# A change to a kernel

A Trainium2 kernel in raw Bass. Each change is traced through the code before it is run; then its result is given, and at the end why.

## The inputs

From the reference program:

~~~python
D_MODEL = 1024
BATCH = 1
SEQ = 1024
DEPTH = 2
DEC_BATCH = 8
DEC_SEQ = 1
PAST_LEN = 256
PAGE_SIZE = 128
HEAD_DIM = 64
A_HEADS = (D_MODEL // 2) // HEAD_DIM
A_WIDTH = A_HEADS * HEAD_DIM
IDX_HEADS = 8
IDX_DIM = 64
TOPK_MAX = 256
Q_BLOCK = 128
B_GDIM = 64
B_GROUPS = (D_MODEL // 2) // B_GDIM
B_WIDTH = B_GROUPS * B_GDIM
CHUNK = 128
C_HDIM = 64
C_HEADS = D_MODEL // C_HDIM
DECAY_LORA = 64
AAA_LORA = 64
MV_LORA = 32
N_EVEN = (DEPTH + 1) // 2
N_ODD = DEPTH // 2
N_VRES = max(N_ODD - 1, 0)
ALPHA = (2 * DEPTH) ** 0.25
BETA = (8 * DEPTH) ** -0.25
LN_EPS = 1e-5
GN_EPS = 64e-5
EVEN_SIZES = (A_WIDTH, A_WIDTH, A_WIDTH, IDX_HEADS * IDX_DIM, IDX_DIM, IDX_HEADS, A_WIDTH, B_WIDTH, B_WIDTH, B_WIDTH)
EVEN_IN = sum(EVEN_SIZES)
EVEN_SPLIT = tuple(sum(EVEN_SIZES[: i + 1]) for i in range(len(EVEN_SIZES) - 1))
kernel_name = "dsa_gmlp_rwkv7_deepnorm_hybrid_step"
F32 = jnp.float32
~~~

The reference program's inputs, by name, type and shape:

~~~text
x_prompt: float32 [1, 1024, 1024]
x_sample: float32 [8, 1, 1024]
cache_k: float32 [1, 20, 128, 8, 64]
cache_v: float32 [1, 20, 128, 8, 64]
cache_idx_k: float32 [1, 20, 128, 64]
state_wkv: float32 [1, 8, 16, 64, 64]
state_shift: float32 [1, 8, 1024]
page_table: int32 [8, 2]
ln_g: float32 [2, 1024]
ln_b: float32 [2, 1024]
e_w_in: float32 [1, 1024, 4168]
e_w_out: float32 [1, 1024, 1024]
b_ws: float32 [1, 8, 128, 128]
b_bs: float32 [1, 8, 128]
b_ln_g: float32 [1, 512]
b_ln_b: float32 [1, 512]
c_mu: float32 [1, 6, 1024]
c_w_in: float32 [1, 4, 1024, 1024]
c_w0: float32 [1, 1024]
c_w1: float32 [1, 1024, 64]
c_w2: float32 [1, 64, 1024]
c_a0: float32 [1, 1024]
c_a1: float32 [1, 1024, 64]
c_a2: float32 [1, 64, 1024]
c_v0: float32 [0, 1024]
c_v1: float32 [0, 1024, 32]
c_v2: float32 [0, 32, 1024]
c_kk: float32 [1, 1024]
c_ka: float32 [1, 1024]
c_rk: float32 [1, 16, 64]
c_lnx_g: float32 [1, 1024]
c_lnx_b: float32 [1, 1024]
c_w_out: float32 [1, 1024, 1024]
~~~

## The kernel

This version passes the check below. Parts that the changes do not touch are left out, as marked.

~~~python
from contextlib import ExitStack, contextmanager
import numpy as np
import concourse.bass as bass
from concourse import mybir
F32 = mybir.dt.float32
BF16 = mybir.dt.bfloat16
I32 = mybir.dt.int32
ALU = mybir.AluOpType
ACT = mybir.ActivationFunctionType
AX = mybir.AxisListType
P = 128
D = 1024
KD = D // P
T = 1024
# ... lines 15 to 25 left out
EVEN_IN = COL_GB + AW
# ... lines 27 to 30 left out
    def __init__(self, eng, sem, first=0):
        self.eng, self.sem, self.n = eng, sem, first
# ... lines 33 to 57 left out
    def sem(name):
        mine.append(nc.alloc_semaphore(prefix + name))
        return mine[-1]
# ... lines 61 to 72 left out
def phase_even_in(nc, g, xT):
    with ExitStack() as c:
        sb = lambda n, s, d=F32: c.enter_context(nc.sbuf_tensor(n, s, d))
        sem = phase_semaphores(nc, c, "")
# ... lines 77 to 146 left out
        def evacuate(eng, copy, done, parity):
            for n, (si, t) in enumerate(order):
# ... lines 149 to 154 left out
                copy(stage[0:rows(t), n % NB, 0:cw], ps[n % NB][0:rows(t), 0:cw]).then_inc(done, 1)
# ... lines 156 to 165 left out
        def _(act):
            evacuate(act, nc.scalar.copy, ev_a, 1)
# ... lines 168 to 182 left out
def phase_sample_scores(nc, g, xT, score_s, lrow, room):
    with ExitStack() as c:
        sb = lambda n, s, d=F32: c.enter_context(nc.sbuf_tensor(n, s, d))
        sem = phase_semaphores(nc, c, "")
# ... lines 187 to 254 left out
        def _(dve):
# ... lines 256 to 260 left out
            link(nc.vector.tensor_tensor(heads(qi_s[:]), heads(qi_s[:]), ki_s[:].unsqueeze(1).broadcast_to([DB, H, HD]), ALU.mult))
# ... lines 262 to 269 left out
            for b in range(DB):
                link(nc.vector.tensor_tensor(prod[:].rearrange("p g (h d) -> p g h d", h=H),
                                             ic[:, b].unsqueeze(2).broadcast_to([P, 2, H, HD]),
                                             heads(qib[:, b]).unsqueeze(1).broadcast_to([P, 2, H, HD]), ALU.mult))
# ... lines 274 to 276 left out
            link(nc.vector.tensor_tensor(ix[:], ix[:], wib[:].unsqueeze(2).broadcast_to([P, DB, 2, H]), ALU.mult))
            nc.vector.tensor_reduce(sc[:], ix[:], AX.X, ALU.add).then_inc(scored, 1)
            for b in range(DB):
                link(nc.vector.tensor_tensor(prod[:], kc[:, b], qb[:, b].unsqueeze(1).broadcast_to([P, 2, AW]), ALU.mult))
# ... lines 281 to 312 left out
        def _(act):
            act.dma_start(w[:], g["e_w_in"][:, COL_GA:COL_GA + AW].rearrange("(k p) n -> p k n", p=P)).then_inc(w_in, 16)
            for t in range(NT + 1):
# ... lines 316 to 322 left out
                nc.scalar.copy(stage[:, t % 4, 0:m], ps_ga[t % 3][:, 0:m]).then_inc(ga_read, 1)
# ... lines 324 to 328 left out
def phase_index(nc, g, xT, qT, kT, score, score_s):
    with ExitStack() as c:
        sb = lambda n, s, d=F32: c.enter_context(nc.sbuf_tensor(n, s, d))
        sem = phase_semaphores(nc, c, "")
# ... lines 333 to 467 left out
        def _(act):
            n = 0
            for kind, m in groups:
                act.wait_ge(pe_done, n + 1)
                if kind == "ki":
                    for h in range(2):
                        r = slice(h * HD, (h + 1) * HD)
                        ins = nc.scalar.copy(kiT[r, h, m * AW:(m + 1) * AW], ps[n % NB][r])
# ... lines 476 to 478 left out
                nc.scalar.copy(blocks(kind, m)[1], ps[n % NB][:]).then_inc(act_done, 1)
# ... lines 480 to 490 left out
            for q, (s, t) in enumerate(rest):
# ... lines 492 to 495 left out
                if is_gate[s]:
# ... lines 497 to 500 left out
                    nc.scalar.copy(stage[:, q % 4, 0:m], ps[n % NB][:, 0:m]).then_inc(act_done, 1)
                else:
                    nc.scalar.copy(stage[:, q % 4, 0:m], ps[n % NB][:, 0:m]).then_inc(act_done, 1)
# ... lines 504 to 560 left out
def phase_attend(nc, g, qT, kT, score):
    with ExitStack() as c:
        sb = lambda n, s, d=F32: c.enter_context(nc.sbuf_tensor(n, s, d))
        sem = phase_semaphores(nc, c, "")
# ... lines 565 to 579 left out
        ps_s = [c.enter_context(nc.psum_tensor(f"at_pss{i}", [P, T], F32)) for i in range(2)]
        ps_t = [c.enter_context(nc.psum_tensor(f"at_pst{i}", [P, AW], F32)) for i in range(2)]
        ps_o = [c.enter_context(nc.psum_tensor(f"at_pso{i}", [P, AW], F32)) for i in range(2)]
# ... lines 583 to 621 left out
        def _(pe):
# ... lines 623 to 635 left out
            def attend_values(u):
# ... lines 637 to 641 left out
                for n in groups_of(u):
                    _, k0, m = tg[n]
                    pe.wait_ge(ev, n + 1)
                    for j in range(m):
                        last = nc.tensor.matmul(ps_o[i % 2][:, h * HD:(h + 1) * HD], pT[:, n % 4, j * P:(j + 1) * P],
                                                v[:, k0 + j, h * HD:(h + 1) * HD], start=(k0 + j == 0), stop=(k0 + j == i))
                    last.then_inc(pv, 1)
            for u, (i, h) in enumerate(units):
# ... lines 650 to 653 left out
                for s0, w in pieces(keys_of(i)):
                    last = nc.tensor.matmul(ps_s[u % 2][:, s0:s0 + w], qT[:, h // 2, i * P:(i + 1) * P], kz[:, h, s0:s0 + w],
# ... lines 656 to 665 left out
        def _(act):
# ... lines 667 to 674 left out
            for h in range(0, H, 2):
                nc.scalar.copy(kz[0:HD, h], kT[0:HD, h // 2]).then_inc(kz_a, 1)
# ... lines 677 to 685 left out
        def _(dve):
            link = Chain(dve, link_v)
            def finish(i):
# ... lines 689 to 695 left out
                link(nc.vector.tensor_tensor(o[:, i % 2].rearrange("p (h d) -> p h d", h=H),
                                             ps_o[i % 2][:].rearrange("p (h d) -> p h d", h=H),
                                             rden[:, a:b].unsqueeze(2).broadcast_to([P, H, HD]), ALU.mult))
# ... lines 699 to 708 left out
            for u, (i, h) in enumerate(units):
# ... lines 710 to 714 left out
                nc.vector.tensor_tensor_reduce(s[:, u % 2, 0:n], ps_s[u % 2][:, 0:n], bias[:, u % 2, 0:n], 1.0, -HUGE,
# ... lines 716 to 724 left out
class SampleAttend:
    def __init__(self, nc, g, score_s, lrow, sb, sem, ident, ps, ps_back):
# ... lines 727 to 734 left out
        self.ps_p, self.ps_v, self.ps_o = ps[:, 0:2 * H * DB], ps[:, 2 * H * DB:2 * H * DB + DB * 8], ps_back
# ... lines 736 to 754 left out
    def logits(self, dve):
# ... lines 756 to 759 left out
        link(nc.vector.tensor_tensor(lrow[:], lrow[:], self.score_s[0:DB, 0:SKEYS].unsqueeze(1).broadcast_to([DB, H, SKEYS]), ALU.add))
        link(nc.vector.tensor_reduce(mx[:], lrow[:], AX.X, ALU.max))
        nc.vector.tensor_tensor(lrow[:], lrow[:], mx[:].unsqueeze(2).broadcast_to([DB, H, SKEYS]), ALU.subtract).then_inc(self.shifted, 1)
    def shares(self, dve):
# ... lines 764 to 767 left out
        nc.vector.tensor_tensor(lrow[:], lrow[:], den[:].unsqueeze(2).broadcast_to([DB, H, SKEYS]), ALU.mult).then_inc(self.probs, 1)
    def own_value(self, dve):
# ... lines 770 to 773 left out
        self.link(nc.vector.tensor_tensor(self.vp[:].rearrange("p (h d) -> p h d", h=H), self.v_s[:].rearrange("p (h d) -> p h d", h=H),
                                          self.lrow[:, :, PAST:PAST + 1].broadcast_to([DB, H, HD]), ALU.mult))
# ... lines 776 to 782 left out
    def gate(self, dve, out):
        dve.wait_ge(self.back, 1)
        self.link(self.nc.vector.tensor_tensor(out, self.ps_o[0:DB, :], self.vp[:], ALU.add))
# ... lines 786 to 803 left out
    def turn_back(self, pe):
        pe.wait_ge(self.oT_d, 1)
        for ct in range(4):
            last = self.nc.tensor.transpose(self.ps_o[0:DB, ct * P:(ct + 1) * P], self.oT[:, ct, :], self.ident[:])
# ... lines 808 to 811 left out
def phase_gate_out(nc, g, score_s, lrow, x_of):
    with ExitStack() as c:
        sb = lambda n, s, d=F32: c.enter_context(nc.sbuf_tensor(f"go_{n}", s, d))
        sem = phase_semaphores(nc, c, "go_")
# ... lines 816 to 833 left out
        ps_s = c.enter_context(nc.psum_tensor("go_pss", [P, AW], F32))
# ... lines 835 to 839 left out
        tr, srcT_d, mm, y_d, link_v, var_d, rstd_d = (sem(n) for n in ("tr", "srcT_d", "mm", "y_d", "link", "var_d", "rstd_d"))
        stored, bv_out = [sem(f"stored{i}") for i in range(2)], sem("bv_out")
        side = SampleAttend(nc, g, score_s, lrow, sb, sem, ident, ps_s, ps_x)
# ... lines 843 to 970 left out
        def _(act):
            for s in range(NT + 4):
# ... lines 973 to 980 left out
                if 1 <= s <= LAST + 1:
                    t = s - 1
                    m = rows(t)
                    for half in range(2):
# ... lines 985 to 987 left out
                        nc.scalar.copy(srcT[:, t % 2, half * 4:half * 4 + 4, 0:m],
# ... lines 989 to 995 left out
        def _(pool):
            nc.gpsimd.memset(nhalf[:], -0.5).then_inc(half_d, 1)
            pool.wait_ge(half_d, 1)
            for s in range(NT + 4):
# ... lines 1000 to 1008 left out
                if s >= 3:
                    t = s - 3
                    m, k = rows(t), t % 2
                    pool.wait_ge(var_d, t + 1)
                    nc.gpsimd.tensor_tensor(rstd[0:m, k:k + 1], veps[0:m, k:k + 1], nhalf[0:m], ALU.pow).then_inc(rstd_d, 1)
        @block.vector
        def _(dve):
# ... lines 1016 to 1029 left out
            def gate(t):
# ... lines 1031 to 1035 left out
                if t < LAST:
                    dve.wait_ge(mix, t + 1)
                    link(nc.vector.tensor_tensor(hd(o), hd(ps_x[:]), bs[:].unsqueeze(2).broadcast_to([P, H, HD]), ALU.add))
                else:
                    dve.wait_ge(vn_d, t + 1)
                    link(nc.vector.tensor_tensor(hd(o), hd(vn[0:m, k]), w00[:].unsqueeze(2).broadcast_to([DB, H, HD]), ALU.mult))
                    link(nc.vector.tensor_tensor(hd(o), hd(o), b00[:].unsqueeze(2).broadcast_to([DB, H, HD]), ALU.add))
                nc.vector.tensor_tensor(o, o, sg[0:m, k], ALU.mult).then_inc(gated, 1)
            def finish(t):
# ... lines 1045 to 1056 left out
                nc.vector.tensor_scalar(veps[0:m, k:k + 1], mv[0:m, 1:2], LN_EPS, None, ALU.add).then_inc(var_d, 1)
# ... lines 1058 to 1087 left out
def phase_out(nc, name, ident_d, src_d, w_d, residual_of, gain_d, bias_d, dests_of, beside):
    with ExitStack() as c:
        sb = lambda n, s, d=F32: c.enter_context(nc.sbuf_tensor(f"{name}_{n}", s, d))
        sem = phase_semaphores(nc, c, f"{name}_")
# ... lines 1092 to 1105 left out
        tr, srcT_d, mm, y_d, link_v, var_d, rstd_d, link_p = (sem(n) for n in ("tr", "srcT_d", "mm", "y_d", "link", "var", "rstd_d", "linkp"))
# ... lines 1107 to 1172 left out
        def _(act):
# ... lines 1174 to 1178 left out
            for n in range(2 * (NT + 1)):
# ... lines 1180 to 1186 left out
                nc.scalar.copy(srcT[:, t % 2, hf * 4:hf * 4 + 4, 0:m],
                               ps_t[n % 4][:].rearrange("p (j n) -> p j n", j=4)[:, :, 0:m]).then_inc(srcT_d, 1)
        @block.gpsimd
        def _(pool):
            nc.gpsimd.memset(nhalf[:], -0.5).then_inc(link_p, 1)
            pool.wait_ge(link_p, 1)
            for t in tiles:
                m, k = rows(t), t % 2
                side.gpsimd(pool, t)
                pool.wait_ge(var_d, t + 1)
                nc.gpsimd.tensor_tensor(rstd[0:m, k:k + 1], veps[0:m, k:k + 1], nhalf[0:m], ALU.pow).then_inc(rstd_d, 1)
        @block.vector
        def _(dve):
            link = Chain(dve, link_v)
            total = [0, 0]
            for t in tiles:
# ... lines 1203 to 1216 left out
                nc.vector.tensor_scalar(veps[0:m, k:k + 1], mv[0:m, 1:2], LN_EPS, None, ALU.add).then_inc(var_d, 1)
                dve.wait_ge(rstd_d, t + 1)
                link(nc.vector.tensor_scalar(y[0:m, k], y[0:m, k], mv[0:m, 0:1], rstd[0:m, k:k + 1], ALU.subtract, ALU.mult))
# ... lines 1220 to 1225 left out
CL = 64
PAIRS = D // P
CHUNKS = T // CL
# ... lines 1229 to 1232 left out
QP = PAIRS // 2
PC = QP * CHUNKS
# ... lines 1235 to 1239 left out
def phase_rwkv_in(nc, g, smp, pcs):
    with ExitStack() as c:
        sb = lambda n, s, d=F32: c.enter_context(nc.sbuf_tensor(f"ri_{n}", s, d))
        sem = phase_semaphores(nc, c, "ri_")
# ... lines 1244 to 1261 left out
        cs, ep, sq, nrm, kkn, tk, b_ = (one(18 + i) for i in range(7))
# ... lines 1263 to 1270 left out
        after = xT[:].rearrange("p k t -> p (k t)")
# ... lines 1272 to 1284 left out
        r_ev, k_ev, sq_d, ep_d, em_d, ex_d, nrm_d, M_ev = (sem(n) for n in ("r_ev", "k_ev", "sq_d", "ep_d", "em_d", "ex_d", "nrm_d", "M_ev"))
# ... lines 1286 to 1312 left out
        def _(sp):
# ... lines 1314 to 1345 left out
            for h in range(2):
                sp.dma_start(g["Tt"][h, BLK:CL, :, 0:BLK], none[:].unsqueeze(1).broadcast_to([BLK, PAIRS * CHUNKS, BLK])).then_inc(none_out, 16)
# ... lines 1348 to 1357 left out
            for x in range(ITEMS + 3):
# ... lines 1359 to 1377 left out
                if x >= 3:
# ... lines 1379 to 1382 left out
                    sp.dma_start(g["M"][ct * CHUNKS + c0:ct * CHUNKS + c0 + n // CL].rearrange("c q t -> q c t"),
# ... lines 1384 to 1499 left out
        def _(pe):
# ... lines 1501 to 1540 left out
            for x in range(ITEMS + 2):
# ... lines 1542 to 1555 left out
                if 0 <= y < ITEMS:
                    pe.wait_ge(sq_d, y + 1)
                    pe.wait_ge(nrm_d, y) if y else pe.wait_ge(lo_ev, 2 * (ITEMS - 1))
                    wd = PIECES[item(y)[1]][1]
                    nc.tensor.matmul(ps_n[:, 0:wd], same[:], sq[:, 0:wd], start=True, stop=True).then_inc(n_mm, 1)
                if x < ITEMS:
# ... lines 1562 to 1565 left out
                    if x >= 2:
                        pe.wait_ge(sq_d, x - 1)
# ... lines 1568 to 1606 left out
            for i in range(2 * NVG):
# ... lines 1608 to 1619 left out
                if i < 4:
                    pe.wait_ge(r_ev, ITEMS)
                    pe.wait_ge(sq_d, ITEMS)
# ... lines 1623 to 1639 left out
        def _(act):
# ... lines 1641 to 1660 left out
            for x in range(ITEMS + 2):
                ct, q = item(x)
                y, z, p = x - 1, x - 2, x % 2
                if x < ITEMS:
# ... lines 1665 to 1680 left out
                    nc.scalar.copy(r_sb[:, p, 0:wd], ps_r[p][:, 0:wd]).then_inc(r_ev, 1)
                if 0 <= y < ITEMS:
# ... lines 1683 to 1686 left out
                    nc.scalar.activation(nrm[:, 0:wd], ps_n[:, 0:wd], ACT.Sqrt).then_inc(nrm_d, 1)
                if x < ITEMS:
# ... lines 1689 to 1696 left out
                    nc.scalar.copy(k_sb[:, p, 0:wd], ps_k[p][:, 0:wd]).then_inc(k_ev, 1)
                    nc.scalar.activation(sq[:, 0:wd], ps_k[p][:, 0:wd], ACT.Square, scale=cols[:, 2, ct:ct + 1]).then_inc(sq_d, 1)
                if z >= 0:
# ... lines 1700 to 1703 left out
                    nc.scalar.copy(Mst[:, z % 2, 0:n], ps_M[:, 0:n]).then_inc(M_ev, 1)
# ... lines 1705 to 1708 left out
            nc.scalar.copy(bon[:].rearrange("p t h -> p (t h)"), ps_b[:, 0:NT * 2 * PAIRS]).then_inc(bon_d, 1)
            def turned(bt):
# ... lines 1711 to 1713 left out
                nc.scalar.copy(Dt[:], Db[:, 0].rearrange("p i k -> p k i")).then_inc(Dt_d, 1)
            def corner(bt):
                for r in range(4):
# ... lines 1717 to 1719 left out
                    for h in range(2):
                        hi = slice(h * CL + BLK, (h + 1) * CL)
                        nc.scalar.copy(P2[hi, cc], ps[4][hi, :].rearrange("p (c t) -> p c t", t=BLK)).then_inc(t_ev, 1)
                    act.wait_ge(t_mm, 2 * n + 2)
                    for h in range(2):
                        lo = slice(h * CL, h * CL + BLK)
                        nc.scalar.copy(P1[lo, cc], ps[5][lo, :].rearrange("p (c t) -> p c t", t=BLK)).then_inc(t_ev, 1)
            act.wait_ge(b_d, ITEMS)
            act.wait_ge(smp_d, 5 * PAIRS)
            for i in range(2 * NVG):
# ... lines 1730 to 1739 left out
                if j == 0:
                    if i >= 4:
                        act.wait_ge(v_out[i % 4], 16 * stores_before(i, i % 4))
                    if t < NT:
                        nc.scalar.copy(permuted(vst[:, i % 4]), natural(ps[i % 4][:])).then_inc(v_ev, 1)
                    else:
                        nc.scalar.copy(vst[:, i % 4, 0:P], ps[i % 4][:, 0:P]).then_inc(v_ev, 1)
# ... lines 1747 to 1757 left out
        def _(pool):
            def step(ins, s, value):
                ins.then_inc(s, 1)
                pool.wait_ge(s, value)
            nc.gpsimd.memset(xT[:, :, 0:1], 0.0).then_inc(zero_d, 1)
            nc.gpsimd.memset(none[:], 0.0).then_inc(zero_d, 1)
            for x in range(ITEMS + 1):
# ... lines 1765 to 1768 left out
                if x < ITEMS:
# ... lines 1770 to 1773 left out
                    step(nc.gpsimd.tensor_tensor(ex[:, p, 0:n], cs[:, 0:n], ea[:, x % 3, 0, 0:n], ALU.subtract), csx_d, x + 1)
                    pool.wait_ge(ep_d, x + 1)
                    c0 = PIECES[q][0] // CL
                    step(nc.gpsimd.tensor_copy(pcs[:, ct, c0:c0 + n // CL], ep[:, 0:n].rearrange("p (c t) -> p c t", t=CL)[:, :, CL - 1]), pc_d, x + 1)
# ... lines 1778 to 1794 left out
            for i, (a, t) in enumerate(tiles):
# ... lines 1796 to 1799 left out
                bh = bon[:, t].rearrange("q (p o) -> q o p", o=2)[:, :, a * QP:(a + 1) * QP].unsqueeze(3).broadcast_to([P, 2, QP, CL])
# ... lines 1801 to 1808 left out
        def _(dve):
            def step(ins, s, value):
                ins.then_inc(s, 1)
                dve.wait_ge(s, value)
            def shift(n, q):
# ... lines 1814 to 1825 left out
                if q == 2:
                    step(nc.vector.tensor_tensor(tS[:], dS[:], mu[:, MIX[n]].unsqueeze(2).broadcast_to([P, KD, DB]), ALU.mult), smix, 2 * n + 1)
# ... lines 1828 to 1838 left out
            step(nc.vector.tensor_tensor(dS[:], prv[:], xs[:], ALU.subtract), ready, 1)
# ... lines 1840 to 1880 left out
                    dve.wait_ge(k2_d, y + 1)
                    step(nc.vector.tensor_tensor(K[:, p, 0:n], tk[:, 0:n], em[:, p, 0:n], ALU.mult), K_d, y + 1)
                    dve.wait_ge(b_d, y + 1)
                    step(nc.vector.tensor_tensor(B[:, p, 0:n], b_[:, 0:n], em[:, p, 0:n], ALU.mult), B_d, y + 1)
                    if y >= 2:
                        dve.wait_ge(b_mm, y - 1)
                    step(nc.vector.scalar_tensor_tensor(prod[:, p, 0:n], r_sb[:, p, 0:n], rk, tk[:, 0:n], ALU.mult, ALU.mult), prod_d, y + 1)
                if x >= ITEMS - 2:
                    shift(4, x - ITEMS + 2)
                    shift(5, x - ITEMS + 2)
            def invert(bt):
                dve.wait_ge(nb_in, 64 * (bt + 1))
                if bt:
                    dve.wait_ge(D_out, 80 * bt)
                at = bt * SUB
                step(nc.vector.memset(Db[:], 0.0), sub_v, at + 1)
                step(nc.vector.memset(Db[:].rearrange("p b s t -> p b (s t)")[:, :, 0:BLK * BLK:BLK + 1], 1.0), sub_v, at + 2)
                for i, j in enumerate(range(BLK - 1, 0, -1)):
                    m = BLK - j
                    tm = tmp[:, 0:2 * j * m].rearrange("p (b s t) -> p b s t", b=2, s=j)
                    step(nc.vector.tensor_tensor(tm, Nb[:, :, 0:j, j:j + 1].broadcast_to([P, 2, j, m]),
                                                 Db[:, :, j:j + 1, j:BLK].broadcast_to([P, 2, j, m]), ALU.mult), sub_v, at + 2 * i + 3)
                    step(nc.vector.tensor_tensor(Db[:, :, 0:j, j:BLK], Db[:, :, 0:j, j:BLK], tm, ALU.add), sub_v, at + 2 * i + 4)
            invert(0)
            invert(1)
            dve.wait_ge(xm_d, mixed[(5, 2)])
            dve.wait_ge(lnx_in, 64)
            for i, (a, t) in enumerate(tiles):
                m = AW if t < NT else P
                n = i - i // (NT + 1)
                dve.wait_ge(sig_d, i + 1)
                if i >= 2 and tiles[i - 2][1] < NT:
                    dve.wait_ge(Gg_d, i - 2 - (i - 2) // (NT + 1) + 1)
                elif i >= 2:
                    dve.wait_ge(shift_out, 32 + 64)
                pv = natural(ps[(NVG + i) % 4][:]) if t < NT else ps[(NVG + i) % 4][:, 0:m]
                view = permuted if t < NT else (lambda ap: ap[:, 0:m])
                step(nc.vector.tensor_tensor(view(silu[:, i % 2]), view(sig[:, i % 2]), pv, ALU.mult), silu_d, i + 1)
                if t == NT:
                    continue
                lb = lnx[:, 1].rearrange("q (o n) -> q o n", o=2)[:, :, a * QP * CL:(a + 1) * QP * CL]
                o2 = lambda ap: ap.rearrange("q (o n) -> q o n", o=2)
                dve.wait_ge(vb_d, n + 1)
                step(nc.vector.tensor_tensor(o2(Ab[:, n % 2]), o2(Ab[:, n % 2]), lb, ALU.add), vl_d, n + 1)
                step(nc.vector.tensor_tensor(Ab[:, n % 2], Ab[:, n % 2], silu[:, i % 2], ALU.mult), Ab_d, n + 1)
GN_EPS = 64e-5
GROUPS = 2
QUADS = CHUNKS // QP
BLOCKS = GROUPS * QUADS
HOPS = BLOCKS * QP
DEEP = 3
SETS = 8
AHEAD = 6
def phase_wkv(nc, g, pcs):
    with ExitStack() as c:
        sb = lambda n, s, d=F32: c.enter_context(nc.sbuf_tensor(f"wk_{n}", s, d))
        sem = phase_semaphores(nc, c, "wk_")
        eye, mb = sb("eye", [P, CL]), sb("mb", [P, 2, CL])
        DRA = sb("DRA", [P, 3, DEEP, QP, QP, CL])
        Bt, Kt = sb("B", [P, 2, QP, QP, CL]), sb("K", [P, 2, QP, QP, CL])
        Tt = sb("T", [P, DEEP, QP, QP, CL])
        VU = sb("VU", [P, DEEP, QP, 2, QP, CL])
        KB, rr = sb("KB", [P, 2, QP, QP, 2, CL]), sb("rr", [P, 2, QP, QP, 2, CL])
# ... lines 1944 to 1949 stand in the diff
        xu = c.enter_context(nc.psum_tensor("wk_xu", [P, 2, AW], F32))
        ps_x, ps_u = (xu[:, :, i * P:(i + 1) * P].rearrange("p q (i d) -> p q i d", i=2) for i in range(2))
        os = [c.enter_context(nc.psum_tensor(f"wk_os{i}", [P, 2, QP, CL], F32)) for i in range(2)]
        ps_o, ps_s = [b[:, 0] for b in os], [b[:, 1] for b in os]
        ps_i = [c.enter_context(nc.psum_tensor(f"wk_i{i}", [P, 2, AW], F32)) for i in range(2)]
        c_in, bk_in = sem("c_in"), [sem(f"bk_in{i}") for i in range(2)]
        ra_in, t_in, v_in, g_in = ([sem(f"{n}{i}") for i in range(3)] for n in ("ra_in", "t_in", "v_in", "g_in"))
# ... lines 1957 to 1963 stand in the diff
        def place(j):
            m, r = divmod(j, SETS)
            return m, r % QP, 2 * (r // QP)
        def sets_at(cc):
            return [j for j in (AHEAD + 2 * cc, AHEAD + 2 * cc + 1) if j < SETS * BLOCKS]
        @block.sync
        def _(sp):
            def by_channel(name, m):
                gr, qd = divmod(m, QUADS)
                return g[name].rearrange("(p q) t -> q p t", q=P)[:, gr * QP:(gr + 1) * QP, qd * QP * CL:(qd + 1) * QP * CL].rearrange("q p (c t) -> q p c t", t=CL)
            def by_token(name, h, m):
                gr, qd = divmod(m, QUADS)
                k = (h * PAIRS + gr * QP) * CL
                return g[name][qd * QP * CL:(qd + 1) * QP * CL, k:k + QP * CL].rearrange("(c t) n -> t c n", t=CL)
            def load_bk(m):
                if m >= 2:
                    sp.wait_ge(i_mm, SETS * (m - 1))
                for name, buf in (("B", Bt), ("K", Kt)):
                    sp.dma_start(buf[:, m % 2], by_channel(name, m)).then_inc(bk_in[m % 2], 16)
            def load_ra(m):
                if m >= DEEP:
                    sp.wait_ge(o_mm, QP * (m - DEEP + 1))
                for i, name in ((1, "R"), (2, "A")):
                    sp.dma_start(DRA[:, i, m % DEEP], by_channel(name, m)).then_inc(ra_in[m % DEEP], 16)
            def load_tv(m):
                gr, qd = divmod(m, QUADS)
                if m >= DEEP:
                    sp.wait_ge(o_mm, QP * (m - DEEP + 1))
                for h in range(2):
                    t4 = g["Tt"][h].rearrange("s (p c) t -> s p (c t)", p=PAIRS)
                    for q in range(2):
                        p0 = gr * QP + 2 * q
                        sp.dma_start(Tt[half(h ^ q), m % DEEP, 2 * q:2 * q + 2].rearrange("s p c t -> s p (c t)"),
                                     t4[:, p0:p0 + 2, qd * QP * CL:(qd + 1) * QP * CL]).then_inc(t_in[m % DEEP], 16)
                    sp.dma_start(VU[half(1 - h), m % DEEP, :, h].rearrange("t c p d -> t c (p d)"), by_token("v", h, m)).then_inc(v_in[m % DEEP], 16)
            def load_g(m):
                if m >= 2:
                    sp.wait_ge(z_d, m - 1)
                for name, buf in (("Gg", Gg), ("Ab", Ab)):
                    for h in range(2):
                        sp.dma_start(buf[half(h), m % 2].rearrange("t c p d -> t c (p d)"), by_token(name, h, m)).then_inc(g_in[m % 2], 16)
            def store(m):
                sp.wait_ge(z_d, m + 1)
                for h in range(2):
                    sp.dma_start(by_token("gated", h, m), z[half(h), m % 2].rearrange("t c p d -> t c (p d)")).then_inc(z_out[m % 2], 16)
                if m % QUADS == QUADS - 1:
                    gr = m // QUADS
                    sp.wait_ge(fin_d, gr + 1)
                    for h in range(2):
                        sp.dma_start(g["p_wkv"].rearrange("(p h) v k -> h v p k", h=2)[h, :, gr * QP:(gr + 1) * QP], fin[half(h), gr]).then_inc(fin_out, 16)
            load_bk(0)
            load_ra(0)
            sp.dma_start(mb[:], g["c_mb"]).then_inc(c_in, 16)
            for h in range(2):
                sp.dma_start(eye[half(h)], g["c_ident"][half(h), half(h)]).then_inc(c_in, 16)
            load_tv(0)
            load_bk(1)
            load_ra(1)
            load_tv(1)
            load_g(0)
            for m in range(BLOCKS):
                if m + 2 < BLOCKS:
                    load_bk(m + 2)
                    load_ra(m + 2)
                    load_tv(m + 2)
                if m:
                    store(m - 1)
                if m + 1 < BLOCKS:
                    load_g(m + 1)
            store(BLOCKS - 1)
            sp.wait_ge(fin_out, 32 * GROUPS)
            for i in range(2):
                sp.wait_ge(z_out[i], 16 * 2 * BLOCKS // 2)
        @block.tensor
        def _(pe):
            def mm(out, lhsT, rhs, start, stop):
                return nc.tensor.matmul(out, lhsT, rhs, start=start, stop=stop, skip_group_check=True)
            def chunk_products(j):
                m, p, k0 = place(j)
                if j % SETS == 0:
                    pe.wait_ge(bk_in[m % 2], 32 * (m // 2 + 1))
                    pe.wait_ge(ra_in[m % DEEP], 32 * (m // DEEP + 1))
                    pe.wait_ge(dec_d, m + 1)
                if j >= 2:
                    pe.wait_ge(i_kb, j - 1)
                    pe.wait_ge(i_r, 3 * (j - 1))
                for e in range(2):
                    k = k0 + e
                    for h in range(2):
                        mm(ps_i[j % 2][half(h), h, e * 192:e * 192 + 2 * CL], Bt[half(h), m % 2, p, k], DRA[half(h), 0:2, m % DEEP, p, k], True, True)
                    for h in range(2):
                        last = mm(ps_i[j % 2][half(1 - h), h, e * 192:(e + 1) * 192], Kt[half(h), m % 2, p, k], DRA[half(h), :, m % DEEP, p, k], True, True)
                last.then_inc(i_mm, 1)
            def over(fn):
                for i in range(2):
                    for q in range(2):
                        for h in range(2):
                            last = fn(q, i, h, 2 * q + i)
                return last
            pe.wait_ge(c_in, 48)
            for j in range(AHEAD):
                chunk_products(j)
            for cc in range(HOPS):
                n, k = divmod(cc, QP)
                b2, b3, st = n % 2, n % DEEP, cc % 2
                fill = sets_at(cc)
                if k in (0, 2):
                    ready = SETS * n + 4 + 2 * k
                    pe.wait_ge(i_kb, ready)
                    pe.wait_ge(i_r, 3 * ready)
                if k == 0:
                    pe.wait_ge(v_in[b3], 32 * (n // DEEP + 1))
                    if n % QUADS == 0:
                        pe.wait_ge(state_zero, n // QUADS + 1)
                if cc:
# ... lines 2079 to 2085 stand in the diff
                        p = 2 * q + i
                        for h in range(2):
                            last = mm(ps_x[half(h ^ q), q, i], DRA[half(h), 2, b3, p, k], S[half(h), st, p], False, True)
                        if i == 1:
                            last.then_inc(x_mm[q], 1)
                if cc >= 2:
                    pe.wait_ge(O_d, cc - 1)
                over(lambda q, i, h, p: mm(ps_o[st][half(h), p], DRA[half(h), 1, b3, p, k], S[half(h), st, p], p == 0, False)).then_inc(rs_mm, 1)
                if fill:
                    chunk_products(fill[0])
                if k == 0:
                    pe.wait_ge(t_in[b3], 64 * (n // DEEP + 1))
                pe.wait_ge(X_d, 2 * cc + 2)
                over(lambda q, i, h, p: mm(ps_u[half(h), q, i], Tt[half(h ^ q), b3, p, k], X[half(h ^ q), q, i], False, True)).then_inc(u_mm, 1)
                if fill:
                    chunk_products(fill[1])
                pe.wait_ge(U_d, 2 * cc + 2)
                if cc:
                    pe.wait_ge(O_d, cc)
                over(lambda q, i, h, p: mm(ps_s[1 - st][half(h), p], KB[:, b2, p, k, h], VU[:, b3, k, h, p], p == 0, True)).then_inc(s_mm, 1)
                pe.wait_ge(rs_mm, cc + 1)
# ... lines 2107 to 2113 stand in the diff
        def _(act):
            def keep_kb(j):
                m, p, k0 = place(j)
                act.wait_ge(i_mm, j + 1)
                if m >= 2:
# ... lines 2119 to 2124 stand in the diff
                n, k = divmod(cc, QP)
                for q in range(2):
                    act.wait_ge(x_mm[q], cc + 1)
                    nc.scalar.copy(X[:, q], ps_x[:, q]).then_inc(X_d, 1)
# ... lines 2129 to 2157 stand in the diff
        def _(pool):
            def step(ins, s, value):
                ins.then_inc(s, 1)
                pool.wait_ge(s, value)
            def decays(m):
                gr, qd = divmod(m, QUADS)
                if m >= DEEP:
                    pool.wait_ge(i_mm, SETS * (m - DEEP + 1))
                nc.gpsimd.tensor_tensor(DRA[:, 0, m % DEEP], eye[:].unsqueeze(1).unsqueeze(1).broadcast_to([P, QP, QP, CL]),
                                        pcs[:, gr * QP:(gr + 1) * QP, qd * QP:(qd + 1) * QP].unsqueeze(3).broadcast_to([P, QP, QP, CL]), ALU.mult).then_inc(dec_d, 1)
            pool.wait_ge(c_in, 48)
            for m in range(DEEP):
                decays(m)
            for n in range(BLOCKS):
                pool.wait_ge(mean_d, 2 * n + 2)
                step(nc.gpsimd.tensor_tensor(flat(O[:, n % 2]), flat(O[:, n % 2]), per(0), ALU.subtract), xc_d, n + 1)
                if n + DEEP < BLOCKS:
                    decays(n + DEEP)
                pool.wait_ge(yn_d, n + 1)
                pool.wait_ge(g_in[n % 2], 64 * (n // 2 + 1))
                step(nc.gpsimd.tensor_tensor(z[:, n % 2], z[:, n % 2], Gg[:, n % 2], ALU.mult), yg_d, n + 1)
                step(nc.gpsimd.tensor_tensor(z[:, n % 2], z[:, n % 2], Ab[:, n % 2], ALU.add), z_d, n + 1)
        @block.vector
        def _(dve):
            def step(ins, s, value):
                ins.then_inc(s, 1)
                dve.wait_ge(s, value)
            def keep_r(j):
                m, p, k0 = place(j)
                dve.wait_ge(i_kb, j + 1)
                if m >= 2:
                    dve.wait_ge(o_mm, QP * (m - 1))
                v4 = ps_i[j % 2][:, :, 0:384].rearrange("q h (k t) -> q h k t", k=2)
                nc.vector.tensor_tensor(rr[:, m % 2, p, k0:k0 + 2].rearrange("q k h t -> q h k t"), v4[:, :, :, CL:2 * CL],
                                        mb[:, 1].unsqueeze(1).unsqueeze(1).broadcast_to([P, 2, 2, CL]), ALU.mult).then_inc(i_r, 1)
                for h in range(2):
                    x = half(1 - h)
                    nc.vector.tensor_tensor(ak[x, m % 2, p, k0:k0 + 2], v4[x, h, :, 2 * CL:3 * CL],
                                            mb[x, 0].unsqueeze(1).broadcast_to([CL, 2, CL]), ALU.mult).then_inc(i_r, 1)
            def post(n, i):
                o = O[:, n % 2]
                if i == 0:
                    dve.wait_ge(O_d, QP * (n + 1))
                    if n:
                        dve.wait_ge(xc_d, n)
                    step(nc.vector.tensor_reduce(stat[:, 0], flat(o), AX.X, ALU.add), mean_d, 2 * n + 1)
                    step(nc.vector.tensor_scalar(stat[:, 0], stat[:, 0], 1.0 / CL, None, ALU.mult), mean_d, 2 * n + 2)
                elif i == 1:
                    dve.wait_ge(sq_d, n + 1)
                    if n:
                        dve.wait_ge(std_d, n)
                    step(nc.vector.tensor_reduce(stat[:, 1], flat(sq[:]), AX.X, ALU.add), var_d, 2 * n + 1)
                    step(nc.vector.tensor_scalar(stat[:, 1], stat[:, 1], 1.0 / CL, GN_EPS, ALU.mult, ALU.add), var_d, 2 * n + 2)
                else:
                    dve.wait_ge(std_d, n + 1)
                    step(nc.vector.reciprocal(stat[:, 2], stat[:, 2]), rstd_d, n + 1)
                    if n >= 2:
                        dve.wait_ge(z_out[n % 2], 32 * (n // 2))
                    step(nc.vector.tensor_tensor(flat(z[:, n % 2]), flat(o), per(2), ALU.mult), yn_d, n + 1)
            dve.wait_ge(c_in, 48)
            for j in range(AHEAD):
                keep_r(j)
            for cc in range(HOPS):
                n, k = divmod(cc, QP)
                fill = sets_at(cc)
                gr = n // QUADS
                if k == 0 and n % QUADS == 0:
# ... lines 2225 to 2241 stand in the diff
    late = (NT,)
    BH = DB * 16
    NPAR = 2 + 4 * DB
    def __init__(self, nc, g, smp, c, ident, ident_in, ps, load_src):
        self.nc, self.g, self.ch, self.ident, self.ident_in, self.ps, self.load_src = nc, g, smp, ident, ident_in, ps, load_src
        BH = self.BH
        sb = lambda n, s, d=F32: c.enter_context(nc.sbuf_tensor(f"ws_{n}", s, d))
        sem = phase_semaphores(nc, c, "ws_")
        self.vec = sb("vec", [BH, 5, HD])
        self.v, self.gate = sb("v", [BH, HD]), sb("gate", [BH, HD])
        self.par = sb("par", [BH, 4, HD])
        self.S, work = sb("S", [BH, HD, HD]), sb("work", [BH, 2 * HD * HD])
        self.prod, self.Sw = (work[:, i * HD * HD:(i + 1) * HD * HD].rearrange("p (v k) -> p v k", v=HD) for i in range(2))
        self.tok = work[0:DB, 0:5 * D].rearrange("p (q d) -> p q d", q=5)
        self.w, self.b, self.k2, self.t, self.sa, self.o, self.o2 = (sb(n, [BH, HD]) for n in ("w", "b", "k2", "t", "sa", "o", "o2"))
        self.bon, self.mean, self.var, self.rstd, self.nhalf = (sb(n, [BH, 1]) for n in ("bon", "mean", "var", "rstd", "nhalf"))
        self.c_in, self.s_in, self.vec_out, self.vec_in = (sem(n) for n in ("c_in", "s_in", "vec_out", "vec_in"))
        (self.tr, self.tok_d, self.link_v, self.half_d, self.w_d, self.k2_d, self.Sw_d, self.less_d, self.vk_d, self.S_d, self.var_d,
         self.rstd_d, self.z_d, self.stored) = (sem(n) for n in (
            "tr", "tok_d", "link", "half_d", "w_d", "k2_d", "Sw_d", "less_d", "vk_d", "S_d", "var_d", "rstd_d", "z_d", "stored"))
        self.over_v = lambda ap: ap.unsqueeze(1).broadcast_to([BH, HD, HD])
        self.over_k = lambda ap: ap.unsqueeze(2).broadcast_to([BH, HD, HD])
    def loads(self, sp):
        pass
    def sync(self, sp, t):
        g, heads = self.g, lambda ap: ap.rearrange("b (h d) -> (b h) d", d=HD)
        if t == 0:
            sp.dma_start(self.S[:], g["state_wkv"]).then_inc(self.s_in, 16)
            sp.wait_ge(self.tok_d, 5)
            sp.dma_start(g["vecs"].rearrange("q b d -> b q d"), self.tok).then_inc(self.vec_out, 16)
            sp.dma_start(self.v[:], heads(g["v"][T:TA])).then_inc(self.c_in, 16)
            sp.dma_start(self.gate[:], heads(g["gate_s"])).then_inc(self.c_in, 16)
            for i, n in enumerate(("c_ka", "c_rk", "c_lnx_g", "c_lnx_b")):
                for q in range(DB):
                    sp.dma_start(self.par[16 * q:16 * q + 16, i], g[n].rearrange("(h d) -> h d", d=HD)).then_inc(self.c_in, 16)
            sp.wait_ge(self.vec_out, 16)
            for i in range(5):
                sp.dma_start(self.vec[:, i], heads(g["vecs"][i])).then_inc(self.vec_in, 16)
        elif t == 4:
            sp.wait_ge(self.S_d, 1)
            sp.dma_start(g["s_wkv"], self.S[:]).then_inc(self.stored, 16)
            sp.wait_ge(self.z_d, 1)
            sp.dma_start(heads(g["gated"][T:TA]), self.o[:]).then_inc(self.stored, 16)
            sp.wait_ge(self.stored, 32)
            self.load_src(sp, NT)
    def tensor(self, pe, t):
        if t == 1:
            for i in range(5):
                if i >= 2:
                    pe.wait_ge(self.tok_d, i - 1)
                for kd in range(KD):
                    last = self.nc.tensor.transpose(self.ps[i % 2][0:DB, kd * P:(kd + 1) * P], self.ch[:, i, kd], self.ident[:])
                last.then_inc(self.tr, 1)
            pe.wait_ge(self.tok_d, 5)
    def scalar(self, act, t):
        if t == 2:
            act.wait_ge(self.vec_in, 80)
            self.nc.scalar.activation(self.w[:], self.vec[:, 2], ACT.Exp, scale=DECAY).then_inc(self.w_d, 1)
    def gpsimd(self, pool, t):
        nc = self.nc
        if t == 0:
            nc.gpsimd.memset(self.nhalf[:], -0.5).then_inc(self.half_d, 1)
        elif t == 1:
# ... lines 2305 to 2307 left out
            nc.gpsimd.tensor_tensor(self.Sw, self.S[:], self.over_v(self.w[:]), ALU.mult).then_inc(self.Sw_d, 1)
# ... lines 2309 to 2313 left out
        elif t == 4:
            pool.wait_ge(self.var_d, 1)
            nc.gpsimd.tensor_tensor(self.rstd[:], self.var[:], self.nhalf[:], ALU.pow).then_inc(self.rstd_d, 1)
    def vector(self, dve, t_):
        nc, ps, over_v, over_k = self.nc, self.ps, self.over_v, self.over_k
        vec, par, S, Sw, prod = self.vec, self.par, self.S, self.Sw, self.prod
# ... lines 2320 to 2330 left out
        elif t_ == 1:
            dve.wait_ge(self.c_in, 16 * self.NPAR)
            dve.wait_ge(self.vec_in, 80)
            link(nc.vector.tensor_scalar(t[:], a_, 1.0, None, ALU.subtract))
# ... lines 2335 to 2340 left out
            link(nc.vector.tensor_tensor(prod, S[:], over_v(kk_), ALU.mult))
            link(nc.vector.tensor_reduce(sa[:], prod, AX.X, ALU.add))
        elif t_ == 2:
            link(nc.vector.tensor_tensor(prod, over_k(sa[:]), over_v(b[:]), ALU.mult))
            dve.wait_ge(self.Sw_d, 1)
            nc.vector.tensor_tensor(S[:], Sw, prod, ALU.subtract).then_inc(self.less_d, 1)
            dve.wait_ge(self.less_d, 1)
        elif t_ == 3:
            dve.wait_ge(self.vk_d, 1)
            nc.vector.tensor_tensor(S[:], S[:], Sw, ALU.add).then_inc(self.S_d, 1)
            dve.wait_ge(self.S_d, 1)
            link(nc.vector.tensor_tensor(prod, S[:], over_v(r_), ALU.mult))
        elif t_ == 4:
# ... lines 2354 to 2359 left out
            link(nc.vector.tensor_scalar(o[:], o[:], mean[:], None, ALU.subtract))
            link(nc.vector.tensor_tensor(o2[:], o[:], o[:], ALU.mult))
            link(nc.vector.tensor_reduce(var[:], o2[:], AX.X, ALU.add))
            nc.vector.tensor_scalar(var[:], var[:], 1.0 / HD, GN_EPS, ALU.mult, ALU.add).then_inc(self.var_d, 1)
# ... lines 2364 to 2368 left out
SCRATCH = {"h": [TA, EVEN_IN], "cat": [T, AW], "x1": [TA, D], "e": [D, TA], "a": [D, TA], "R": [D, T], "A": [D, T], "B": [D, T], "K": [D, T],
           "M": [PAIRS * CHUNKS, P, CL], "Tt": [2, CL, PAIRS * CHUNKS, CL], "Dt": [PAIRS * CHUNKS * 2, BLK, BLK],
           "v": [TA, D], "Gg": [T, D], "Ab": [T, D], "gate_s": [DB, D], "gated": [TA, D], "vecs": [5, DB, D]}
def even_layer(nc, g, x_of):
    with ExitStack() as c:
        sb = lambda n, s: c.enter_context(nc.sbuf_tensor(n, s, F32))
        lrow, score_s = sb("lrow", [DB, H, SKEYS]), sb("score_s", [P, SROW])
        with ExitStack() as c2:
            score, qT, kT = (c2.enter_context(nc.sbuf_tensor(n, s, F32)) for n, s in (("score", [P, OFF[NT]]), ("qT", [P, 4, T]), ("kT", [P, 4, T])))
            with nc.sbuf_tensor("ei_xT", [P, KD, TA], F32) as xT:
# ... lines 2379 to 2383 left out
def dsa_gmlp_rwkv7_step(nc, g):
    tile = lambda a, t: a[t * P:t * P + rows(t)]
    even_layer(nc, g, lambda t: tile(g["x_prompt"], t) if t < NT else g["x_sample"])
    with ExitStack() as c:
        smp = c.enter_context(nc.sbuf_tensor("smp", [P, 5, KD, DB], F32))
        pcs = c.enter_context(nc.sbuf_tensor("pcs", [P, PAIRS, CHUNKS], F32))
        phase_rwkv_in(nc, g, smp, pcs)
        phase_wkv(nc, g, pcs)
# ... lines 2392 to 2397 left out
def kernel(**inputs):
# ... lines 2399 to 2405 left out
    flat = {'x_prompt': (T, D), 'x_sample': (DB, D), 'e_w_in': (D, EVEN_IN), 'cache_k': (-1, P, AW), 'cache_v': (-1, P, AW),
# ... lines 2407 to 2424 left out
    for name in _INS:
        a = np.ascontiguousarray(inputs[name])
        a = a.reshape(flat.get(name, a.shape))
# ... lines 2428 to 2441 left out
~~~

## The check

Each version is built for the chip and then run in the instruction-level simulator with its race detector on. The run must end, and the outputs must be finite and agree with the reference within bounds. A version can fail by a data race, a semaphore race, a deadlock, NaN or inf, wrong values, a read of memory that it has not written, or a refusal by the build. The simulator fills memory that was never written with NaN and refuses most reads of bytes that still belong to an earlier tile.

## Change 1, to the kernel above

~~~diff
--- before.py
+++ after.py
@@ -1944,6 +1944,7 @@
         ak = sb("ak", [P, 2, QP, QP, CL])
         Gg, Ab = sb("Gg", [P, 2, QP, QP, CL]), sb("Ab", [P, 2, QP, QP, CL])
         X, S = sb("X", [P, 2, 2, CL]), sb("S", [P, 2, QP, CL])
+        SP = sb("SP", [P, QP, CL])
         O, sq, z = sb("O", [P, 2, QP, QP, CL]), sb("sq", [P, QP, QP, CL]), sb("z", [P, 2, QP, QP, CL])
         stat = sb("stat", [P, 3, 16])
         fin = sb("fin", [P, 2, QP, CL])
@@ -1957,7 +1958,7 @@
         dec_d, i_mm, i_kb, i_r = sem("dec_d"), sem("i_mm"), sem("i_kb"), sem("i_r")
         av_mm, x_mm, rs_mm, u_mm, s_mm, o_mm = sem("av_mm"), [sem(f"x_mm{q}") for q in range(2)], sem("rs_mm"), sem("u_mm"), sem("s_mm"), sem("o_mm")
         X_d, U_d, S_d, O_d, state_zero = sem("X_d"), sem("U_d"), sem("S_d"), sem("O_d"), sem("state_zero")
-        fin_mm, fin_d = sem("fin_mm"), sem("fin_d")
+        SP_d, fin_mm, fin_d = sem("SP_d"), sem("fin_mm"), sem("fin_d")
         mean_d, xc_d, sq_d, var_d, std_d, rstd_d, yn_d, yg_d, z_d = (sem(n) for n in ("mean_d", "xc_d", "sq_d", "var_d", "std_d", "rstd_d", "yn_d", "yg_d", "z_d"))
         z_out, fin_out = [sem(f"z_out{i}") for i in range(2)], sem("fin_out")
         block = c.enter_context(nc.Block())
@@ -2079,7 +2080,7 @@
                     pe.wait_ge(U_d, 2 * cc)
                 over(lambda q, i, h, p: mm(ps_x[half(h ^ q), q, i], ak[half(1 - h), b2, p, k], VU[half(1 - h), b3, k, h, p], i == 0, False)).then_inc(av_mm, 1)
                 if cc:
-                    pe.wait_ge(S_d, 4 * cc)
+                    pe.wait_ge(S_d, cc)
                 pe.wait_ge(av_mm, cc + 1)
                 for i in range(2):
                     for q in range(2):
@@ -2107,7 +2108,7 @@
                 over(lambda q, i, h, p: mm(ps_o[st][half(h), p], rr[:, b2, p, k, h], VU[:, b3, k, h, p], False, True)).then_inc(o_mm, 1)
                 if k == QP - 1 and n % QUADS == QUADS - 1:
                     gr = n // QUADS
-                    pe.wait_ge(S_d, 4 * (cc + 1))
+                    pe.wait_ge(S_d, cc + 1)
                     over(lambda q, i, h, p: mm(ps_s[1 - st][half(h), p], S[half(h), 1 - st, p], eye[half(h)], True, True)).then_inc(fin_mm, 1)
                     pe.wait_ge(fin_d, gr + 1)
         @block.scalar
@@ -2119,6 +2120,11 @@
                     act.wait_ge(o_mm, QP * (m - 1))
                 src = ps_i[j % 2][:, :, 0:384].rearrange("q h (k t) -> q h k t", k=2)[:, :, :, 0:CL]
                 nc.scalar.copy(KB[:, m % 2, p, k0:k0 + 2].rearrange("q k h t -> q h k t"), src).then_inc(i_kb, 1)
+            def root(n):
+                act.wait_ge(var_d, 2 * n + 2)
+                if n:
+                    act.wait_ge(yn_d, n)
+                nc.scalar.activation(stat[:, 2], stat[:, 1], ACT.Sqrt).then_inc(std_d, 1)
             for j in range(AHEAD):
                 keep_kb(j)
             for cc in range(HOPS):
@@ -2129,29 +2135,27 @@
                 act.wait_ge(u_mm, cc + 1)
                 for h in range(2):
                     nc.scalar.copy(VU[half(h), n % DEEP, k, h].rearrange("t (q i) d -> t q i d", q=2), ps_u[half(h)]).then_inc(U_d, 1)
+                if n and k == 2:
+                    act.wait_ge(xc_d, n)
+                    if n >= 2:
+                        act.wait_ge(var_d, 2 * (n - 1))
+                    nc.scalar.activation(sq[:], O[:, (n - 1) % 2], ACT.Square).then_inc(sq_d, 1)
+                if n >= 2 and k == 0:
+                    root(n - 2)
                 for j in sets_at(cc):
                     keep_kb(j)
                 act.wait_ge(o_mm, cc + 1)
                 if k == 0 and n >= 2:
                     act.wait_ge(yn_d, n - 1)
                 nc.scalar.copy(O[:, n % 2, k], ps_o[cc % 2]).then_inc(O_d, 1)
-                if n and k == 1:
-                    act.wait_ge(xc_d, n)
-                    if n >= 2:
-                        act.wait_ge(var_d, 2 * (n - 1))
-                    nc.scalar.activation(sq[:], O[:, (n - 1) % 2], ACT.Square).then_inc(sq_d, 1)
-                if n and k == 3:
-                    act.wait_ge(var_d, 2 * n)
-                    nc.scalar.activation(stat[:, 2], stat[:, 1], ACT.Sqrt).then_inc(std_d, 1)
                 if k == QP - 1 and n % QUADS == QUADS - 1:
                     gr = n // QUADS
                     act.wait_ge(fin_mm, gr + 1)
                     nc.scalar.copy(fin[:, gr], ps_s[1 - cc % 2]).then_inc(fin_d, 1)
+            root(BLOCKS - 2)
             act.wait_ge(xc_d, BLOCKS)
-            act.wait_ge(var_d, 2 * (BLOCKS - 1))
             nc.scalar.activation(sq[:], O[:, (BLOCKS - 1) % 2], ACT.Square).then_inc(sq_d, 1)
-            act.wait_ge(var_d, 2 * BLOCKS)
-            nc.scalar.activation(stat[:, 2], stat[:, 1], ACT.Sqrt).then_inc(std_d, 1)
+            root(BLOCKS - 1)
         per = lambda i: stat[:, i].unsqueeze(2).broadcast_to([P, 16, CL])
         flat = lambda ap: ap.rearrange("q c p d -> q (c p) d")
         @block.gpsimd
@@ -2225,17 +2229,25 @@
                     if n:
                         dve.wait_ge(fin_mm, gr)
                     step(nc.vector.memset(S[:, cc % 2], 0.0), state_zero, gr + 1)
+                    nc.vector.memset(SP[:], 0.0).then_inc(SP_d, 1)
+                dve.wait_ge(SP_d, cc + 1)
                 dve.wait_ge(s_mm, cc + 1)
                 if cc:
                     dve.wait_ge(o_mm, cc)
-                ch = cc % CHUNKS
-                for p in range(QP):
-                    nc.vector.scalar_tensor_tensor(S[:, (cc + 1) % 2, p], S[:, cc % 2, p], pcs[:, gr * QP + p, ch:ch + 1], ps_s[1 - cc % 2][:, p],
-                                                   ALU.mult, ALU.add).then_inc(S_d, 1)
+                nc.vector.tensor_tensor(S[:, (cc + 1) % 2], SP[:], ps_s[1 - cc % 2], ALU.add).then_inc(S_d, 1)
+                ch = cc % CHUNKS + 1
+                if ch < CHUNKS:
+                    dve.wait_ge(S_d, cc + 1)
+                    nc.vector.tensor_tensor(SP[:], S[:, (cc + 1) % 2], pcs[:, gr * QP:(gr + 1) * QP, ch:ch + 1].broadcast_to([P, QP, CL]), ALU.mult).then_inc(SP_d, 1)
                 for j in fill:
                     keep_r(j)
-                if n and k in (0, 2, 3):
-                    post(n - 1, {0: 0, 2: 1, 3: 2}[k])
+                if n and k == 0:
+                    post(n - 1, 0)
+                if n >= 2 and k == 1:
+                    post(n - 2, 2)
+                if n and k == 3:
+                    post(n - 1, 1)
+            post(BLOCKS - 2, 2)
             for i in range(3):
                 post(BLOCKS - 1, i)
 class SampleStep:
~~~

### Trace

1. Hunks in order.
- New SBUF tensor `SP` [P, QP, CL], which is 4*64*4 = 1024 bytes per partition.
- New semaphore `SP_d`.
- PE waits on `S_d` drop from `4 * cc` to `cc`, and from `4 * (cc + 1)` to `cc + 1`.
- ACT gains `root(n)`, which reads `stat[:, 1]` and writes `stat[:, 2]`.
- In the ACT loop the square moves from k == 1 after the O copy to k == 2 before `keep_kb`. The square root moves from k == 3 of the next block to k == 0 two blocks later. The tail changes to match.
- On DVE, four `scalar_tensor_tensor` become one add from `SP` and `ps_s`, then one multiply into `SP`. `post(n-1,0)` stays at k == 0, stage 1 moves from k == 2 to k == 3, and stage 2 moves from k == 3 to k == 1 one block later. The tail adds `post(BLOCKS - 2, 2)`.

2. Constants. CHUNKS = 1024/64 = 16, PAIRS = 8, QP = 4, QUADS = 4, BLOCKS = 8, HOPS = 32. Hop cc gives n = cc // 4 and k = cc % 4.

3. `SP` and `SP_d`. Does the count hold? At cc = 0 the memset makes `SP_d` 1, and the wait is `cc + 1` = 1. After the add, ch = 1 < 16, so the multiply raises it to 2, which is what cc = 1 waits for. At cc = 15, ch = 16, so there is no multiply. The total then is 1 + 15 = 16, and the wait there is 16. At cc = 16 (n = 4, n % 4 == 0) the memset makes 17 and the wait is 17. At cc = 31 the wait is 32, met by 17 + 15. The first reader of `SP` follows the memset through `dve.wait_ge(SP_d, cc + 1)`.

4. Is `SP` overwritten while the add still reads it? The multiply follows `dve.wait_ge(S_d, cc + 1)`, which is the add's own completion. At cc = 16 the memset comes after `dve.wait_ge(fin_mm, gr)`. PE raised `fin_mm` only after `S_d` reached 16, so the add at cc = 15 is done. Both are ordered.

5. Operands. The add has one PSUM input (`ps_s[1 - cc % 2]`) and one SBUF input, both [P, 4, 64] fp32, so the single-PSUM-input limit holds. `pcs[:, gr*QP:(gr+1)*QP, ch:ch+1]` is [P, 4, 1] broadcast to [P, 4, 64], all on partitions from 0. Both are legal. `pcs` was filled in the earlier phase and the old code read it too.

6. `S` and the PSUM bank. Each `os[i]` is 2*4*64*4 = 2048 bytes, one bank holding `ps_o[i]` and `ps_s[i]`. The DVE add at hop cc reads `os[1 - cc%2]`. PE writes that bank next at hop cc+1 through `rs_mm`, which in its queue follows `pe.wait_ge(S_d, cc + 1)`. One increment per hop makes that value mean the add of hop cc. The add writes `S[(cc+1)%2]`, whose last readers were PE's matmuls of hop cc-1, closed by `dve.wait_ge(o_mm, cc)`. The lowered constants agree with one increment each.

7. `stat`. `root(n)` waits on `var_d` 2n+2 and on `yn_d` n, so `stat[:, 2]` is free of post(n-1, 2). `post(n,1)` waits on `std_d` n before overwriting `stat[:, 1]`, meaning root(n-1) has finished reading it. Both directions are covered.

8. Square at k == 2. At cc = 6 (n = 1) ACT waits on `xc_d` 1. That needs `mean_d` 2 from post(0,0) on DVE at cc = 4, which needs `O_d` 4 from ACT at cc = 3. All of these come earlier. `sq_d` becomes 1. DVE at cc = 7 then runs post(0,1) and raises `var_d` to 2. No cycle in block 1.

9. Now the start of block 2, ACT at cc = 8, n = 2, k = 0. It waits on `x_mm[q]` 9 and copies X twice, making `X_d` 18. It waits on `u_mm` 9 and makes `U_d` 18. Then `root(0)` waits on `var_d` 2, which cc = 7 supplied, and `std_d` becomes 1. `keep_kb` runs for j = 22 and 23, served by PE's chunk products of hop 8. Then come `act.wait_ge(o_mm, cc + 1)` = 9, and
`if k == 0 and n >= 2: act.wait_ge(yn_d, n - 1)`, that is `yn_d` ≥ 1.

10. Who raises `yn_d` to 1? Only post(0, 2), in its last line. The new DVE code calls it with `if n >= 2 and k == 1: post(n - 2, 2)`, so for n = 2 it runs at cc = 9. Before the change it ran at n = 1, k = 3, cc = 7. Can DVE reach the end of cc = 9 while ACT stands at cc = 8?

11. DVE at cc = 8: `s_mm` 9 arrives, the add and multiply run, `keep_r` runs for its fill, and post(1,0) waits on `O_d` 8 (hops 0 to 7 copied) and `xc_d` 1. All are met. At cc = 9 it has `SP_d` 10, then waits at `dve.wait_ge(s_mm, cc + 1)` = 10.

12. PE at cc = 9. Its earlier waits, `U_d` 18, `S_d` 9 and `O_d` 8 among them, are all met. Then `pe.wait_ge(X_d, 2 * cc + 2)` = 20 precedes `u_mm`, and `s_mm` comes later still in the same program. `X_d` is raised only by `nc.scalar.copy(X[:, q], ps_x[:, q]).then_inc(X_d, 1)` on ACT, twice per hop. ACT has reached hop 8, so it stands at 18. The two for hop 9 lie behind ACT's wait on `yn_d`.

13. The ring closes: ACT at cc = 8 needs `yn_d` 1 from DVE at cc = 9. DVE needs `s_mm` 10 from PE at cc = 9. PE needs `X_d` 20 from ACT at cc = 9. GpSimd does not break it: after `xc_d` 1 it waits at `pool.wait_ge(yn_d, n + 1)` = 1, and it does not raise `yn_d`. Each engine issues its own program in order, so no schedule gets around this. Could the `yn_d` wait be skipped? n = 2 exists because BLOCKS = 8, and the wait was kept unchanged.

14. Remaining place, the tail: `post(BLOCKS - 2, 2)` waits on `std_d` 7 from `root(6)`, placed before ACT's last square. It would be consistent, but it is never reached.

15. Weighing. The sum split, the semaphore counts, the banks and the `stat` reuse all hold, and no race was found before hop 8. The delayed normalising stage stands one hop after the O copy that still waits for it. Forecast: the run stops at hop 8 to 9 of the WKV phase with ACT, PE, DVE and GpSimd all waiting, a certain deadlock.

Verdict before the run: it deadlocks (chance of passing: 2 in 100).

### Result

The version deadlocked.

~~~text
DeadlockException: Deadlock detected!
simulate(): machine quiescent with 42 timeline(s) still parked — deadlock:
  core 0 I-12834: parked on SemWait { wait: SyncWait { sync_type: semaphore, id: 142, ant_name: Some("wk_z_d"), wait_mode: sem_ge_imm, wait_value: Some(1), wait_reg: None }, receive_overhead_ns: 0 }
  core 0 I-13754: parked on SemWait { wait: SyncWait { sync_type: semaphore, id: 126, ant_name: Some("wk_X_d"), wait_mode: sem_ge_imm, wait_value: Some(20), wait_reg: None }, receive_overhead_ns: 29 }
  core 0 I-15611: parked on SemWait { wait: SyncWait { sync_type: semaphore, id: 140, ant_name: Some("wk_yn_d"), wait_mode: sem_ge_imm, wait_value: Some(1), wait_reg: None }, receive_overhead_ns: 8 }
[cut]
~~~

## Trying a fix

Steps 9 to 13 found it. In the cut message, PE's `wk_X_d` 20 is hop 9's wait; `wk_yn_d` 1 is the withheld count, and `wk_z_d` 1 is `store(0)` behind it. `post(n - 2, 2)` must run by `k == 0`; that needs no third `O` buffer.

~~~diff
--- before.py
+++ after.py
@@ -2244,5 +2244,5 @@
                 if n and k == 0:
                     post(n - 1, 0)
-                if n >= 2 and k == 1:
+                if n >= 2 and k == 0:
                     post(n - 2, 2)
                 if n and k == 3:
~~~

At hop 8 `root(0)`, the X and U copies and `keep_kb` precede ACT's `yn_d` wait, so DVE gets `s_mm` 9, its `i_kb` counts and `std_d` 1, then raises `yn_d`. `post(n - 1, 0)` needs only `O_d` 4n and `xc_d` n-1, both earlier. Sums and space are unchanged, and the tail still calls `post(6, 2)` before the last block. The remaining risk is an ordering fault beyond hop 8 that the deadlock hid; the `stat`, `z` and `SP` waits recount cleanly. Chance of passing: 90 in 100.

The patched version passed the check.

The pass confirms that feeding `yn_d` by hop 4n ends the ring; the patched version was not run on a chip. "must run by `k == 0`" holds only while `O` has two slots: a third, with the wait lowered to n - 2, would cure it too. The patch gives up the one-hop delay of stage 2: the block's first `O` copy now waits for `post(n - 1, 0)` and `post(n - 2, 2)` of its own hop.

## Why change 1 failed

A buffer-reuse wait must be fed by work that needs nothing issued after the wait. With two slots, block n's first `O` copy reuses the slot of block n - 2, so it needs `post(n - 2, 2)` finished. The rule is in the code's waits.

Before the change `post(n - 1, ...)` at k == 3 fed it one hop ahead.

A chip would hang too: the Trainium skill's page on debugging hangs names unsatisfiable semaphore waits as a cause.

The trace in hindsight. Steps 9 to 13 decided it and hold.

Step 6 is false in "PE writes that bank next at hop cc+1 through `rs_mm`". At cc = 15 and 31 the `fin_mm` matmuls write `ps_s[1 - st]` first, in the same hop. `pe.wait_ge(S_d, cc + 1)` orders them, so its no-race finding stands.

Step 15's list of waiting engines leaves out sync, whose `store(0)` needs `z_d` 1. No second fault was named. The patched version keeps the `SP` split and the `S_d` counts, so its pass bears out the findings of steps 3 to 7.

To carry over. When a pipeline stage is moved to a later hop, recompute in which hop its semaphore is raised, and check every kept wait on it, above all the buffer-reuse wait that the old depth of two slots fixed.
